# A change to a kernel

A Trainium2 kernel in Tile. Each change is traced through the code before it is run; then its result is given, and at the end why.

## The inputs

From the reference program:

~~~python
D_MODEL = 1024
BATCH = 1
SEQ = 512
DEPTH = 1
HEAD_DIM = 64
GRID_W = 64
NA_HEADS = 8
NA_WIN_ROWS = 8
NA_WIN_COLS = 16
NA_QCOL_BLOCK = 16
NA_KCOL_BLOCK = NA_QCOL_BLOCK + NA_WIN_COLS
DIL_CONFIGS = ((128, 1), (512, 4), (2048, 16))
DIL_HEADS_PER_GROUP = 4
DIL_N_GROUPS = len(DIL_CONFIGS)
DIL_QBLOCK = 64
ROT_DIM = HEAD_DIM // 4
ROPE_THETA = 500000.0
NA_WIDTH = NA_HEADS * HEAD_DIM
DIL_WIDTH = DIL_N_GROUPS * DIL_HEADS_PER_GROUP * HEAD_DIM
DIL_OUT_WIDTH = DIL_HEADS_PER_GROUP * HEAD_DIM
IN_WIDTH = 3 * NA_WIDTH + 3 * DIL_WIDTH + 2 * D_MODEL
PEER_HEADS = 8
PEER_NKEYS = 128
PEER_NEXPERTS = PEER_NKEYS * PEER_NKEYS
PEER_QDIM = 256
PEER_TOPK = 16
PEER_CHUNK = 256
PLE_DIM = 256
RMS_EPS = 1e-6
DEPTH_2 = 2
CHUNK = 64
N_EVEN = (DEPTH_2 + 1) // 2
N_ODD = DEPTH_2 // 2
DIFF_HEADS = 4
DIFF_HEAD_DIM = 64
DIFF_V_DIM = 2 * DIFF_HEAD_DIM
DIFF_WIDTH = DIFF_HEADS * DIFF_V_DIM
Q_BLOCK = 128
POOL_WINDOWS = (2, 4, 8, 16)
POOL_GROUPS = len(POOL_WINDOWS)
def setup_inputs(seed=0):
    out = dict(first_inputs(seed))
    for name, value in second_inputs(seed + 1).items():
        if name != "x":
            out[name + "_2"] = value
    return out
def setup_inputs(seed=0):
    import zlib
    import numpy as np
    out = dict(_drawn_inputs(seed))
    spreads = {}
    factors = {'qk_norm_dil': 2.931,
     'norm_ple': 3.419,
     'norm_final_2': 8.08,
     'ab_lambda_2': 3.387,
     'ab_subln_2': 5.201,
     'gla_b_gk_2': 3.288,
     'gla_norm_2': 27.522,
     'norm_ffn_2': 3.887}
    for name, (base, spread) in spreads.items():
        noise = np.random.default_rng([zlib.crc32(name.encode()), seed]).standard_normal(out[name].shape)
        drawn = base * np.exp(spread * noise) if base else spread * noise
        out[name] = jnp.asarray(drawn.astype(out[name].dtype))
    for name, factor in factors.items():
        out[name] = (out[name] * factor).astype(out[name].dtype)
    return out
~~~

## The kernel

This version passes the check below. Parts that the changes do not touch are left out, as marked.

~~~python
import math
from contextlib import ExitStack
import numpy as np
import concourse.bass as bass
import concourse.tile as tile
from concourse import mybir
F32 = mybir.dt.float32
F32R = mybir.dt.float32r
BF16 = mybir.dt.bfloat16
I32 = mybir.dt.int32
U32 = mybir.dt.uint32
AF = mybir.ActivationFunctionType
OP = mybir.AluOpType
AX = mybir.AxisListType
PSUM = bass.MemoryType.PSUM
D = 1024
T = 512
EPS = 1e-6
SUMS, SPREAD = 21, 24
AB_ORDER = [(w[0], int(w[1])) for w in "q0 k0 q1 k1 q2 k2 q3 k3 v0 v1 v2 v3 u3 u2 u1 u0".split()]
AB_OUT = [(w[0], int(w[1])) for w in "a0 a1 a2 a3 b3 b2 b1 b0".split()]
NEG = -1.0e30
class Net:
    def __init__(self, tc, ctx, a, units):
        self.tc, self.nc, self.a = tc, tc.nc, a
        P = lambda name, bufs, **k: ctx.enter_context(tc.tile_pool(name=name, bufs=bufs, **k))
# ... lines 27 to 42 left out
    def nm(self, s="t"):
        self.n_names += 1
        return f"{s}{self.n_names}"
    def psum(self, tag, shape=(128, 512)):
        bufs = {"mm": 2, "s": 2, "pt": 2, "o": 1, "n": 1}[tag]
        return self.ps.tile(list(shape), F32, tag=tag, bufs=bufs, name=self.nm(tag))
    def slot(self, s="t", dt=F32):
        return self.slots.tile([128, 512], dt, tag="slot", name=self.nm(s))
    def pairs(self, n, s):
        return [(self.slot(s, F32R), self.slot(s, F32R)) for _ in range(n)]
    def small(self, n, s="s"):
        return self.st.tile([128, n], F32, tag=f"small{n}", name=self.nm(s))
    def const(self, name, shape, dt=F32):
        return self.cpool.tile(list(shape), dt, tag=name, name=name)
    def load_const(self, name, eng):
        src = self.a[name]
        t = self.const("c_" + name, src.shape)
        eng.dma_start(t, src)
        return t
    def _load(self, eng=None):
        i = self.loaded
        if i < len(self.units):
            t = self.wraw.tile([128, 1024], F32, tag="raw", name=self.nm("raw"))[:, 0:self.units[i].shape[-1]]
            (eng or self.nc.sync).dma_start(t, self.units[i])
            self.raw[i] = t
        self.loaded += 1
    def _hi(self):
        i = self.hi_to
        if i < len(self.units):
            h = self.wsp.tile([128, 1024], F32R, tag="wh", name=self.nm("wh"), bufs=4)[:, 0:self.raw[i].shape[-1]]
            self.round_hi(h, self.raw[i], self.hi_eng)
            self.hl[i] = h
        self.hi_to += 1
    def _lo(self):
        i = self.lo_to
        if i < len(self.units):
            r, h = self.raw.pop(i), self.hl[i]
            l = self.wsp.tile([128, 1024], F32R, tag="wl", name=self.nm("wl"))[:, 0:r.shape[-1]]
            eng = self.nc.gpsimd if self.lo_eng == "pool" else self.nc.vector
            eng.tensor_tensor(l, r, h.bitcast(F32), OP.subtract)
            self.hl[i] = (h, l)
        self.lo_to += 1
    def round_hi(self, h, x, eng="act"):
        if eng == "act":
            self.nc.scalar.activation(h, x, AF.Copy)
        else:
            self.nc.vector.tensor_copy(h, x)
    def take(self):
        i = self.taken
        while self.lo_to <= i + 2:
            while self.hi_to <= self.lo_to:
                self._hi()
            self._lo()
        while self.hi_to <= i + 3:
            self._hi()
        while self.loaded <= i + 6:
            self._load()
        self.taken += 1
        return self.hl.pop(i)
    def later(self, f, n=1):
        def gen():
            yield n
            f()
        self.spawn(gen())
    def hilo(self, x, hi, lo, eng="act", lag=False):
        self.round_hi(hi, x, eng)
        f = lambda: self.nc.vector.tensor_tensor(lo, x, hi.bitcast(F32), OP.subtract)
        self.later(f) if lag else f()
    def act_tile(self):
        return self.hp.tile([128, 1024], F32R, tag="a", name=self.nm("a"))
    def halves(self, t):
        b = t.bitcast(BF16)
        return b[:, 0:1024], b[:, 1024:2048]
    def act_tiles(self, n):
        t = [self.act_tile() for _ in range(n)]
        return [(v[:, 0:512], v[:, 512:1024]) for v in t]
    def spawn(self, gen):
        self.chains.append([0, gen])
        self._step(self.chains[-1])
    def _step(self, ch):
        try:
            ch[0] = next(ch[1]) or 1
        except StopIteration:
            ch[0] = None
    def tick(self):
        for ch in list(self.chains) + self.launchers[:1]:
            ch[0] -= 1
            if ch[0] <= 0:
                self._step(ch)
        self.chains = [c for c in self.chains if c[0] is not None]
        self.launchers = [c for c in self.launchers if c[0] is not None]
    def drain(self):
        while self.chains or self.launchers:
            self.tick()
    def wait_for(self, d, i):
        def get():
            while i not in d:
                self.tick()
            return d[i]
        return get
    def launch(self, units, make, rate=1):
        def gen():
            for u in units:
                self.spawn(make(u))
                yield rate
        self.launchers.append([1, gen()])
    def mm3(self, ps, wh, wl, act, cols):
        K = len(act)
        for k in range(K):
            ah, al = act[k]() if callable(act[k]) else act[k]
            w = cols(wh, k)
            self.nc.tensor.matmul(ps, w, ah, start=(k == 0), stop=False)
            self.nc.tensor.matmul(ps, w, al, start=False, stop=False)
            self.nc.tensor.matmul(ps, cols(wl, k), ah, start=False, stop=(k == K - 1))
            self.counted()
    def counted(self):
        self.n_mm += 3
        self.mm_done += 3
        while self.timed and self.timed[0][0] <= self.mm_done:
            self.timed.pop(0)[1]()
        if self.n_mm >= 12:
            self.n_mm -= 12
            self.tick()
    def at(self, n, f):
        self.timed.append((self.mm_done + n, f))
        self.timed.sort(key=lambda e: e[0])
    def linear(self, act, n_tiles, evac):
        K = len(act)
# ... lines 171 to 183 left out
    def norm_begin(self, gain):
        self.gain = gain
        self.g_act = self.act_tiles(8)
        self.ss = self.cpool.tile([128, 512], F32, tag="ss", name=self.nm("ss"))
        self.lows = []
# ... lines 189 to 193 left out
        def lo():
            nc.vector.scalar_tensor_tensor(l, x, g, h.bitcast(F32), OP.mult, OP.subtract)
# ... lines 196 to 209 left out
    def norm_sums(self):
        ps = self.psum("n")
        for i in range(4):
            self.nc.tensor.matmul(ps[:, i:i + 1], self.ss[:, i * 128:(i + 1) * 128], self.ones[:, 0:1], start=True, stop=True)
        self.rtok = self.keep(4, "rtok")
        self.rsqrt(self.rtok, ps[:, 0:4], 1.0 / D)
        return self.expand(self.rtok)
    def norm_spread(self, e):
        self.rstd = self.cpool.tile([128, 512], F32, tag="rstd", name=self.nm("rstd"))
        self.nc.scalar.activation(self.rstd, self.spread_ps(e), AF.Copy)
    def norm_start(self, hook=None, sums=SUMS, spread=SPREAD):
        def first():
            e = self.norm_sums()
            if hook is not None:
                hook()
            self.at(spread, lambda: second(e))
        def second(e):
            self.norm_spread(e)
            pend, self.pend = self.pend, None
            for evac, c, ps in pend:
                evac(c, ps)
        self.pend = []
        self.at(sums, first)
    def expand(self, r):
        e = self.slot("sp")
        self.nc.vector.tensor_copy(e.rearrange("p (i n) -> p i n", i=4), r[:, :, None].to_broadcast([128, 4, 128]))
        return e
    def spread_ps(self, e):
        ps = self.psum("n")
        for i in range(4):
            self.nc.tensor.transpose(ps[:, i * 128:(i + 1) * 128], e[:, i * 128:(i + 1) * 128], self.ident)
        return ps
    def rsqrt(self, out, x, scale, eps=EPS):
        self.rsqrt_b(out, *self.rsqrt_a(x, scale, eps))
    def rsqrt_a(self, x, scale, eps=EPS):
        nc = self.nc
        n = x.shape[-1]
        v, y = self.small(n), self.small(n)
        nc.vector.tensor_scalar(v, x, scale, eps, OP.mult, OP.add)
        nc.scalar.activation(y, v, AF.Sqrt)
        return v, y
    def rsqrt_b(self, out, v, y):
        nc = self.nc
        nc.vector.reciprocal(y, y)
        nc.vector.tensor_tensor(v, v, y, OP.mult)
        nc.vector.tensor_tensor(v, v, y, OP.mult)
        nc.vector.tensor_scalar(v, v, -0.5, 1.5, OP.mult, OP.add)
        nc.vector.tensor_tensor(out, y, v, OP.mult)
    def keep(self, n, s):
        return self.cpool.tile([128, n], F32, tag=s, name=self.nm(s))
    def setup(self):
        nc = self.nc
        self.gains = self.load_const("gains", self.nc.sync)
        self.x = [self.xp.tile([128, 512], F32, tag="x", name=self.nm("x")) for c in range(8)]
        io = self.cpool.tile([128, 512], F32, tag="ss", name="io")[:, 0:128]
        nc.gpsimd.iota(io, pattern=[[1, 128]], base=0, channel_multiplier=-1, allow_small_or_imprecise_dtypes=True)
        for c in range(8):
            (nc.gpsimd if c % 2 else nc.sync).dma_start(self.x[c], self.a["x"][c])
# ... lines 268 to 275 left out
    def tok_major(self, ps, out=lambda t: t, in_=lambda t: t):
        t = self.slot("t")
        self.nc.scalar.activation(out(t), in_(ps), AF.Copy)
        yield 2
        pt = self.psum("pt")
        for j in range(4):
            self.nc.tensor.transpose(pt[:, j * 128:(j + 1) * 128], t[:, j * 128:(j + 1) * 128], self.ident)
        return pt
    def v_tok(self, ps, r, dst, out=lambda t: t, in_=lambda t: t):
        def chain():
            pt = yield from self.tok_major(ps, out, in_)
            v = dst()
            self.nc.vector.tensor_tensor(v.rearrange("p (i d) -> p i d", i=4), pt.rearrange("p (i d) -> p i d", i=4),
                                         r()[:, :, None].to_broadcast([128, 4, 128]), OP.mult)
        self.spawn(chain())
    def row_sums(self, ps, cols, sq, start=True, stop=True):
        for i in range(4):
            self.nc.tensor.matmul(ps[:, cols[i]:cols[i] + 1], sq[:, i * 128:(i + 1) * 128], self.ones[:, 0:1],
                                  start=start, stop=stop)
    def mix1(self, ctx):
        nc = self.nc
        self.slots = ctx.enter_context(self.tc.tile_pool(name="slot1", bufs=31))
        wk = ctx.enter_context(self.tc.tile_pool(name="wk1", bufs=3))
        gp = ctx.enter_context(self.tc.tile_pool(name="gp1", bufs=2))
        slot, pairs = self.slot, self.pairs
        t2x = lambda s: self.xp.tile([128, 512], F32, tag="x", name=self.nm(s))
        self.norm_begin(self.gains[:, 0:8])
        act = self.g_act
        for c in range(8):
            (h, l), g, x = act[c], self.gain[:, c:c + 1], self.x[c]
            nc.scalar.activation(h, x, AF.Copy, scale=g)
            nc.vector.scalar_tensor_tensor(l, x, g, h.bitcast(F32), OP.mult, OP.subtract)
            if c == 0:
                self._hi()
# ... lines 310 to 312 left out
        def squares():
            s2 = [self.ss, slot("ss2")]
            for c in range(8):
                sq = s2[c] if c < 2 else slot("sq")
                nc.scalar.activation(sq, self.x[c], AF.Square)
                if c >= 2:
                    nc.vector.tensor_tensor(s2[c % 2], s2[c % 2], sq, OP.add)
                if c == 1:
                    yield 1
            nc.vector.tensor_tensor(self.ss, self.ss, s2[1], OP.add)
# ... lines 323 to 328 left out
        def tables():
            yield 8
            R = rope.rearrange("p (o i d) -> p o i d", o=2, i=4)
            G = fg.rearrange("p (g d) -> p g d", g=3)
# ... lines 333 to 347 left out
        O = {"nat": (nat_out, nat_out), "na": (na_out, na_in), "res": (res_out, res_in)}
        rtok = {}
        def after0():
# ... lines 351 to 356 left out
            def chain():
                yield 4
                ps = self.psum("n")
                for v, name in enumerate(("na", "res")):
                    s2, = rtok[name]
                    for i in range(4):
                        nc.tensor.matmul(ps[:, v * 4 + i:v * 4 + i + 1], s2[:, i * 128:(i + 1) * 128],
                                         self.ones[:, 0:1], start=True, stop=True)
                r = self.keep(8, "rtok8")
                self.rsqrt(r, ps[:, 0:8], 1.0 / D)
                rtok["na"], rtok["res"] = r[:, 0:4], r[:, 4:8]
            self.spawn(chain())
        def qk_group(n, gi, order, table, dst):
            sums = gp.tile([128, n * 8], F32, tag="sums", name=self.nm("sums"))
            toks = {}
            orders = [order(c) for c in range(n)]
            def first(c, ps):
                pt = yield from self.tok_major(ps, *O[orders[c]])
                sq, x = slot("sq"), slot("xt")
                nc.scalar.activation(x, pt, AF.Copy)
                nc.scalar.activation(sq, pt, AF.Square)
                nc.vector.tensor_reduce(sums[:, c * 8:(c + 1) * 8], sq.rearrange("p (i d) -> p i d", d=64), AX.X, OP.add)
                toks[c] = x
                if c == n - 1:
                    self.spawn(factors())
            def factors():
# ... lines 383 to 389 left out
                nc.vector.tensor_tensor(sums, sums, rb, OP.mult)
                v, y = self.rsqrt_a(sums, 1.0 / 64)
                yield 1
                self.rsqrt_b(sums, v, y)
                nc.vector.tensor_tensor(sums, sums, rb, OP.mult)
                for c in range(n):
                    self.spawn(last(c))
                    yield 1
            def last(c):
# ... lines 399 to 401 left out
                if table is not None:
                    T_ = rt[:, table(c)]
# ... lines 404 to 420 left out
        def v_unit(order, dst):
            return lambda c, ps: self.v_tok(ps, lambda: rtok[order(c)], lambda: dst.setdefault(c, slot("V")), *O[order(c)])
# ... lines 423 to 433 left out
        def softmax_a(s, n):
            m = self.small(1)
            nc.vector.tensor_reduce(m, s, AX.X, OP.max, negate=True)
            z = self.small(1)
            nc.scalar.activation(s, s, AF.Exp, bias=m, accum_out=z)
            return z
        def softmax_b(s, z):
            nc.vector.reciprocal(z, z)
            nc.vector.tensor_scalar(s, s, z, None, OP.mult)
        def transposes(P, n):
            outs = []
            for b in range(0, n, 512):
                w = min(512, n - b)
                pt = self.psum("pt")
                for i in range(0, w, 128):
                    nc.tensor.transpose(pt[:, i:i + 128], P[:, b + i:b + i + 128], self.ident)
                PT = slot("PT")
                nc.scalar.activation(PT[:, :w], pt[:, :w], AF.Copy)
                outs.append(PT)
            return lambda i: outs[i // 4][:, (i % 4) * 128:(i % 4 + 1) * 128]
        def unit(A, n, Dd, ready=lambda u: True):
            def make(u):
                s, z = A(u)
                yield 1
                softmax_b(s, z)
                yield 1
                pt = transposes(s, n(u))
                yield 1
                while not ready(u):
                    yield 1
                Dd(u, pt)
            return make
# ... lines 466 to 469 left out
        def na_bias(h):
            if h < 8 and h not in bias_t:
                b = slot("bias"), slot("bias")
                nc.sync.dma_start(b[0], self.a["nab"][h][:, 0:512])
                nc.sync.dma_start(b[1][:, 0:384], self.a["nab"][h][:, 512:896])
                bias_t[h] = (b[0][:, 0:256], b[1][:, 0:384], b[1][:, 0:384], b[0][:, 256:512])
        def na_A(u):
# ... lines 477 to 483 left out
            nc.tensor.matmul(ps[:, :n], qn[hp][r, j * 128:(j + 1) * 128], kn[hp][r, kt0[j] * 128:kt0[j] * 128 + n],
                             start=True, stop=True)
            s = slot("S")[:, :n]
            nc.vector.scalar_tensor_tensor(s, ps[:, :n], 0.125, bias_t[h][j], OP.mult, OP.add)
            return s, softmax_a(s, n)
        def na_D(u, PT):
# ... lines 490 to 497 left out
            if j == 3 and hh == 1:
                hi, lo = o_na[hp] = self.act_tiles(1)[0]
                v = lambda t: t.rearrange("p (r c) -> p c r", r=8)
                src = acc.pop(hp).rearrange("p (c r) -> p c r", r=8)
                nc.scalar.activation(v(hi), src, AF.Copy)
                nc.vector.tensor_tensor(v(lo), src, v(hi.bitcast(F32)), OP.subtract)
        self.launch([(hp, j, hh) for hp in range(4) for hh in range(2) for j in range(4)],
                    unit(na_A, lambda u: nkt[u[1]] * 128, na_D))
        def d_A(u):
# ... lines 507 to 509 left out
            q = lambda g: qd[g * 2 + hp][w, r * 128:(r + 1) * 128]
            nc.tensor.matmul(pa, q(0), kd[hp][w, :], start=True, stop=True)
            for g in (1, 2):
                nc.tensor.matmul(pb[:, (g - 1) * 128:g * 128], q(g), kd[g * 2 + hp][w, r * 128:(r + 1) * 128],
                                 start=True, stop=True)
            s = wk.tile([128, 768], F32, tag="S", name=self.nm("S"))
            nc.vector.scalar_tensor_tensor(s[:, :512], pa, 0.125, mA[r], OP.mult, OP.add)
            nc.vector.scalar_tensor_tensor(s[:, 512:768], pb[:, :256], 0.125, mB, OP.mult, OP.add)
            return s, softmax_a(s, 768)
        def d_D(u, PT):
# ... lines 520 to 528 left out
            if r == 3 and hh == 1:
                hi, lo = o_dil[hp] = self.act_tiles(1)[0]
                v = lambda t: t.rearrange("p (m r) -> p r m", r=4)
                src = acc.pop(key).rearrange("p (r m) -> p r m", r=4)
                nc.scalar.activation(v(hi), src, AF.Copy)
                nc.vector.tensor_tensor(v(lo), src, v(hi.bitcast(F32)), OP.subtract)
        k_order = lambda c: "res" if c >= 2 else "nat"
        self.linear(act, 6, qk_group(6, 2, res, lambda c: 0, qd))
        self.linear(act, 6, qk_group(6, 3, k_order, lambda c: 1 if c >= 2 else 2, kd))
        def launch_d():
            while len(kd) < 6:
                yield 1
            self.launch([(hp, r, hh) for hp in range(2) for hh in range(2) for r in range(4)],
                        unit(d_A, lambda u: 768, d_D, lambda u: 4 + u[0] in VD), 2)
# ... lines 543 to 545 left out
        def evac_gate(c, ps):
            g = slot("g")
            nc.vector.tensor_tensor(g, ps, self.rstd, OP.mult)
            nc.scalar.activation(g, g, AF.Tanh, scale=0.5)
            gate[c] = g
# ... lines 551 to 553 left out
        def evac_na(c, ps):
            nc.vector.scalar_tensor_tensor(gate[c], gate[c], 1.0, ps, OP.add, OP.mult)
        def evac_dil(c, ps):
            g, g2 = gate[c], gate[c + 8]
            nc.vector.scalar_tensor_tensor(g2, g2, 1.0, ps, OP.add, OP.mult)
            nc.vector.tensor_tensor(g, g, g2, OP.add)
            mg.extend(self.act_tiles(1))
            if c < 7:
                self.hilo(g, *mg[c], lag=True)
            else:
                self.hilo(g, *mg[c], eng="dve")
        self.load_x()
        for c in range(8):
# ... lines 567 to 573 left out
    def peer(self, ctx, ns):
        nc = self.nc
        self.slots = ctx.enter_context(self.tc.tile_pool(name="slot2", bufs=21))
        big = ctx.enter_context(self.tc.tile_pool(name="big2", bufs=2))
        dram = ctx.enter_context(self.tc.tile_pool(name="dram2", bufs=1, space=bass.MemoryType.DRAM))
# ... lines 579 to 582 left out
        nc.scalar.dma_start(keys[:, 0:256], self.a["keys"])
        nc.gpsimd.iota(iota4, pattern=[[1, 128], [0, 4]], base=0, channel_multiplier=0, allow_small_or_imprecise_dtypes=True)
        nc.gpsimd.iota(io16, pattern=[[1, 16]], base=0, channel_multiplier=0, allow_small_or_imprecise_dtypes=True)
        hh = []
        def true_h():
            yield 6
            for c in range(8):
                hh.extend(self.act_tiles(1))
                h, l = hh[c]
                t = slot("th")
                nc.vector.scalar_tensor_tensor(t, self.x[c], self.gain[:, c:c + 1], self.rstd, OP.mult, OP.mult)
                self.hilo(t, h, l, lag=True)
                yield 2
        VI = [slot("VI") for _ in range(4)]
        U = [v.bitcast(U32) for v in VI]
        v_at = lambda i, half, h: i_at(VI, i, half, h)
        def i_at(t, i, half, h, base=0):
            b = base + half * 128 + h * 16
            return t[i][:, b:b + 16]
        done = []
        def top16(it):
            for v, ix, s, r in it:
                nc.vector.max(v[:, 0:8], s)
            for v, ix, s, r in it:
                nc.vector.max_index(ix[:, 0:8], v[:, 0:8], s)
            for v, ix, s, r in it:
                nc.vector.match_replace(r, v[:, 0:8], s, -3.0e38)
            for v, ix, s, r in it:
                nc.vector.max(v[:, 8:16], r)
            for v, ix, s, r in it:
                nc.vector.max_index(ix[:, 8:16], v[:, 8:16], r)
        def query(c, ps):
            h, half = divmod(c, 2)
            def chain():
                q = slot("q")
                nc.scalar.activation(q, ps, AF.Copy)
                yield 2
                pq = self.psum("pt")
                for i in range(4):
                    nc.tensor.matmul(pq[:, i * 128:(i + 1) * 128], q[:, i * 128:(i + 1) * 128],
                                     keys[:, half * 128:half * 128 + 128], start=True, stop=True)
                sc = slot("sc")
                nc.scalar.activation(sc, pq, AF.Copy)
                yield 1
                s2 = slot("sc2")
                for i0 in (0, 2):
                    it = []
                    for i in (i0, i0 + 1):
                        it.append((i_at(VI, i, half, h), i_at(U, i, half, h, 256), sc[:, i * 128:(i + 1) * 128],
                                   s2[:, i * 128:(i + 1) * 128]))
                    top16(it)
                    if i0 == 0:
                        yield 1
                done.append(c)
            self.spawn(chain())
        sel = {}
        def select(i):
# ... lines 640 to 644 left out
            SC, PO = sp[:, 0:128].rearrange("p (h s) -> p h s", h=8), sp.bitcast(U32)[:, 128:256].rearrange("p (h s) -> p h s", h=8)
# ... lines 646 to 661 left out
            g3 = g.rearrange("p (h s) -> p h s", h=8)
            nc.vector.tensor_tensor(g3, SC, SC[:, :, 0:1].to_broadcast([128, 8, 16]), OP.subtract)
            nc.scalar.activation(g, g, AF.Exp, scale=self.rtok[:, i:i + 1])
            q = slot("ab")
            qi = q.bitcast(I32)
            P = sp.bitcast(I32)[:, 128:256]
# ... lines 668 to 677 left out
            r = [f[:, k * 128:(k + 1) * 128] for k in range(4)]
            nc.vector.scalar_tensor_tensor(r[2], r[2], -12.0, r[0], OP.add, OP.subtract)
            nc.vector.tensor_tensor(r[3], r[3], r[1], OP.subtract)
            m = sp[:, 384:512]
            nc.vector.tensor_scalar(m, r[0], 4.0, None, OP.is_ge)
# ... lines 683 to 711 left out
            r = slot("gr")
            nc.vector.tensor_tensor(r[:, 0:128], pt[:, 256:384], o[:, 256:384], OP.subtract)
            nc.vector.tensor_copy(o[:, 384:512], r[:, 0:128])
            nc.vector.tensor_tensor(o[:, 512:640], r[:, 0:128], o[:, 384:512], OP.subtract)
            sel[i] = o
        TB = 32
        Gd = dram.tile([T // TB, 128, 128, TB], F32, name="Gd")
        ad = dram.tile([ns, 128, 512], F32, name="ad")
# ... lines 720 to 732 left out
        def build_g(i):
            o = sel[i]
            it = iota4.rearrange("p (i t) -> p i t", t=4)[:, None].to_broadcast([128, 2, 128, 4])
            for b in range(128 // TB):
                st = big.tile([128, 128, TB], F32, tag="big", name=self.nm("st"))
# ... lines 738 to 773 left out
        C = {}
        G = {}
        def load_g(g):
            G[g] = big.tile([128, T // TB, 8 * TB], F32, tag="big", name=self.nm("G"))
            for q in range(0, T // TB, 4):
                nc.gpsimd.dma_start(G[g][:, q:q + 4, :].rearrange("p b (i t) -> p b i t", t=TB),
                                    Gd[q:q + 4, :, g * 8:(g + 1) * 8, :].rearrange("b p i t -> p b i t"))
                yield 2
        def prepare(g):
            cs = self.act_tiles(8) if g % 2 == 0 else pairs(8, "C")
            C[g] = cs
            gt = G.pop(g)
            src = {}
            def fetch(k):
                if k < 8 and g * 8 + k < ns:
                    src[k] = slot("ar")
                    nc.gpsimd.dma_start(src[k], ad[g * 8 + k])
            fetch(0)
            fetch(1)
            for k in range(8):
# ... lines 794 to 802 left out
                nc.vector.tensor_tensor(v, v, gt[:, :, k * TB:(k + 1) * TB], OP.mult)
                self.hilo(a, *cs[k], lag=True)
        self.spawn(routing())
        def gelu(c, ps):
            a = slot("a")
            nc.scalar.activation(a, ps, AF.Gelu)
            if c < ns:
                nc.gpsimd.dma_start(ad[c], a)
            else:
                held[c] = a
        def up(c):
            self.linear(hh, 1, lambda _, ps: gelu(c, ps))
# ... lines 815 to 823 left out
        for g in range(16):
            last = g == 15
            def evac(c, ps):
                x = self.x[c]
                nc.vector.tensor_tensor(x, ps, x, OP.add)
                if last:
                    if c == 0:
                        self.norm_begin(self.gains[:, 16:24])
                    self.norm_chunk(c)
# ... lines 833 to 836 left out
            else:
                for k in range(2):
                    nc.scalar.dma_start(pT[k], self.a["p"][k])
                    self.hilo(pT[k], *pp[k])
            mine = [c for c in ups if c // 8 == g + 1]
            for c in range(8):
# ... lines 843 to 848 left out
    def linear_one(self, act, c, evac):
        self.linear(act, 1, lambda _, ps: evac(c, ps))
    def peer_units(self, ns):
        a = self.a
        u = [a["peer_w_query"][i] for i in range(16)] + [a["peer_u"][c] for c in range(ns)]
        for g in range(16):
            mine = [c for c in range(ns, 128) if c // 8 == g + 1]
            for c in range(8):
                if c < len(mine):
                    u.append(a["peer_u"][mine[c]])
                u.append(a["peer_v"][g * 8 + c])
        return u
# ... lines 861 to 865 left out
        def evac_p(c, ps):
            pw[c] = slot("pw")
            nc.scalar.activation(pw[c], ps, AF.Copy)
        self.at(SUMS, lambda: self.at(SPREAD, lambda e=self.norm_sums(): self.norm_spread(e)))
        self.linear(pp, 8, evac_p)
        def evac(c, ps):
            t, x = slot("t"), self.x[c]
            nc.vector.tensor_tensor(t, ps, self.rstd, OP.mult)
            nc.scalar.activation(t, t, AF.Tanh, scale=0.5)
            nc.vector.scalar_tensor_tensor(t, t, 1.0, pw[c], OP.add, OP.mult)
            nc.vector.scalar_tensor_tensor(x, t, 0.5, x, OP.mult, OP.add)
            if c == 0:
                self.norm_begin(self.gains[:, 24:32])
            self.norm_chunk(c)
        self.linear(act, 8, evac)
    def mix2(self, ctx):
        nc = self.nc
        self.slots = ctx.enter_context(self.tc.tile_pool(name="slot4", bufs=36))
# ... lines 884 to 893 left out
        def lam():
            l4 = lamv.rearrange("p (k d) -> p k d", k=4)
            nc.vector.tensor_tensor(lt[:, 0:128].rearrange("p (k d) -> p k d", k=2), l4[:, 0:4:2], l4[:, 1:4:2], OP.mult)
            e = self.small(2)
            nc.vector.tensor_reduce(e, lt[:, 0:128].rearrange("p (k d) -> p k d", k=2), AX.X, OP.add)
            nc.scalar.activation(e, e, AF.Exp)
            nc.vector.tensor_tensor(nlam, e[:, 1:2], e[:, 0:1], OP.subtract)
            nc.vector.tensor_scalar(nlam, nlam, -0.2, None, OP.add)
        q, k, V, acc = {}, {}, {}, {}
        out_a, out_b = {}, {}
        def scaled(dst, c, ps):
            t = slot("qk")
            if dst is q:
                nc.vector.scalar_tensor_tensor(t, ps, 0.125, self.rstd, OP.mult, OP.mult)
            else:
                nc.vector.tensor_tensor(t, ps, self.rstd, OP.mult)
            dst[c] = t
        def pool(g, ps):
# ... lines 912 to 914 left out
            def chain():
                s, sh = u, 1
                while sh < w:
                    yield 1
                    n = slot("ws")
                    nc.gpsimd.tensor_copy(n[:, 0:sh], s[:, 0:sh])
                    nc.gpsimd.tensor_tensor(n[:, sh:512], s[:, sh:512], s[:, 0:512 - sh], OP.add)
                    s, sh = n, sh * 2
                yield 1
                r = slot("r")
                nc.vector.tensor_tensor(s[:, 0:w - 1], s[:, 0:w - 1], inv[:, 0:w - 1], OP.mult)
                nc.vector.tensor_tensor(r[:, 0:w - 1], s[:, 0:w - 1], u[:, 0:w - 1], OP.subtract)
                nc.vector.scalar_tensor_tensor(r[:, w - 1:512], s[:, w - 1:512], 1.0 / w, u[:, w - 1:512], OP.mult, OP.subtract)
                yield 1
                p2 = self.psum("s")
                nc.tensor.matmul(p2, pw[:, g * 128:(g + 1) * 128], r, start=True, stop=True)
                out_b[g] = self.act_tiles(1)[0]
                h, l = out_b[g]
                nc.scalar.activation(h, p2, AF.Copy, scale=psc[:, g:g + 1])
                nc.vector.scalar_tensor_tensor(l, p2, psc[:, g:g + 1], h.bitcast(F32), OP.mult, OP.subtract)
            self.spawn(chain())
        def attend(u):
# ... lines 937 to 939 left out
            for m in range(2):
                r = slice(m * 64, m * 64 + 64)
                ps = self.psum("s")
                nc.tensor.matmul(ps[:, :n], q[h][r, i * 128:(i + 1) * 128], k[h][r, :n], start=True, stop=True)
                s = slot("S")
                nc.vector.tensor_tensor(ps[:, n - 128:n], ps[:, n - 128:n], mdiag, OP.add)
                mx, zz = self.small(1), self.small(1)
                nc.vector.tensor_reduce(mx, ps[:, :n], AX.X, OP.max, negate=True)
                nc.scalar.activation(s[:, :n], ps[:, :n], AF.Exp, bias=mx, accum_out=zz)
                S.append(s[:, :n])
                z.append(zz)
            yield 1
            nc.vector.reciprocal(z[1], z[1])
            nc.vector.reciprocal(z[0], z[0])
            nc.vector.tensor_tensor(z[1], z[1], nlam, OP.mult)
            nc.vector.tensor_scalar(S[1], S[1], z[1], None, OP.mult)
            nc.vector.scalar_tensor_tensor(S[0], S[0], z[0], S[1], OP.mult, OP.add)
            yield 1
            pt = self.psum("pt")
            for j in range(i + 1):
                nc.tensor.transpose(pt[:, j * 128:(j + 1) * 128], S[0][:, j * 128:(j + 1) * 128], self.ident)
            PT = slot("PT")
            nc.scalar.activation(PT[:, :n], pt[:, :n], AF.Copy)
            yield 1
            while h not in V:
                yield 1
            if h not in acc:
                acc[h] = self.psum("o")
            for j in range(i + 1):
                nc.tensor.matmul(acc[h][:, i * 128:(i + 1) * 128], V[h][:, j * 128:(j + 1) * 128],
                                 PT[:, j * 128:(j + 1) * 128], start=(j == 0), stop=(j == i))
            if i < 3:
                return
            o, sq = slot("o"), slot("sq")
            src = acc.pop(h)
            nc.scalar.activation(sq, src, AF.Square)
            nc.scalar.activation(o, src, AF.Copy)
            yield 1
            pn = self.psum("n")
            self.row_sums(pn, range(4), sq)
            r = self.small(4)
            self.rsqrt(r, pn[:, 0:4], 1.0 / (128 * 0.64), EPS / 0.64)
            e = self.expand(r)
            yield 1
            pn = self.spread_ps(e)
            nc.vector.scalar_tensor_tensor(o, o, sub, pn, OP.mult, OP.mult)
            out_a[h] = self.act_tiles(1)[0]
            self.hilo(o, *out_a[h], eng="dve")
        def attention():
            for h in range(4):
                while h not in k:
                    yield 1
                for i in range(4):
                    self.spawn(attend((h, i)))
                    yield 1
        self.norm_start()
        self.spawn(attention())
        v_unit = lambda c, ps: self.v_tok(ps, lambda: self.rtok, lambda: V.setdefault(c, slot("V")))
        for kind, n in AB_ORDER:
            f = {"q": lambda c, ps: scaled(q, c, ps), "k": lambda c, ps: scaled(k, c, ps), "v": v_unit, "u": pool}[kind]
            self.linear(act, 1, lambda _, ps, f=f, n=n: f(n, ps))
            if (kind, n) == ("k", 0):
                lam()
        self.residual([self.wait_for(out_a if n == "a" else out_b, i) for n, i in AB_OUT], self.gains[:, 32:40])
        self.drain()
    def gla_early(self):
        nc = self.nc
        w = self.slot("wk")
        nc.gpsimd.dma_start(w[:, 0:128], self.a["w_gk"])
        self.wk = self.const("wk", (128, 256), F32R)
        def split():
            yield 20
            nc.scalar.activation(self.wk[:, 0:128], w[:, 0:128], AF.Copy)
            nc.vector.tensor_tensor(self.wk[:, 128:256], w[:, 0:128], self.wk[:, 0:128].bitcast(F32), OP.subtract)
        self.spawn(split())
    def ffn(self, ctx, gain, name, out=None):
        nc = self.nc
        self.slots = ctx.enter_context(self.tc.tile_pool(name=name, bufs=36))
# ... lines 1018 to 1020 left out
        def up(g):
            hid[g] = self.act_tiles(8) if g % 2 == 0 else self.pairs(8, "hid")
            def evac(c, ps):
                t = slot("t")
                nc.vector.scalar_tensor_tensor(t, ps, 0.0, self.rstd, OP.max, OP.mult)
                nc.scalar.activation(t, t, AF.Square)
                if c < 7:
                    self.hilo(t, *hid[g][c], lag=True)
                else:
                    self.hilo(t, *hid[g][c])
            self.linear(act, 8, evac)
        def down(g):
            if g == 3:
                self.residual(hid[g], gain, last=gain is None)
            else:
                self.linear(hid[g], 8, lambda c, ps: nc.vector.tensor_tensor(self.x[c], ps, self.x[c], OP.add))
            del hid[g]
# ... lines 1038 to 1050 left out
    def ffn_units(self, i):
        w1, w2 = self.a[f"ffn_w1_{i}"], self.a[f"ffn_w2_{i}"]
        up = lambda g: [w1[g * 8 + c] for c in range(8)]
        down = lambda g: [w2[g * 8 + c] for c in range(8)]
        return up(0) + up(1) + down(0) + up(2) + down(1) + up(3) + down(2) + down(3)
    def gla(self, ctx):
        nc = self.nc
        self.slots = ctx.enter_context(self.tc.tile_pool(name="slot6", bufs=36))
# ... lines 1059 to 1079 left out
        def evac_low(_, ps):
            nc.vector.tensor_tensor(low[0:16], ps[0:16], self.rstd[0:16], OP.mult)
            self.spawn(decay())
        self.pend.append((evac_low, 0, ps))
        def decay():
            yield 1
            ab, mn = {}, {}
            for h in range(4):
                pg = self.psum("s")
                nc.tensor.matmul(pg, up[:, h * 128:(h + 1) * 128], low[0:16], start=True, stop=True)
                ab[h], mn[h] = slot("ab"), slot("mn")
                nc.scalar.activation(ab[h], pg, AF.Abs, bias=b_gk[:, h:h + 1])
                nc.vector.tensor_scalar(mn[h], pg, b_gk[:, h:h + 1], 0.0, OP.add, OP.min)
                yield 1
            for h in range(4):
                nc.scalar.activation(ab[h], ab[h], AF.Exp, scale=-1.0)
            for h in range(4):
                nc.scalar.activation(ab[h], ab[h], AF.Ln, bias=1.0)
            yield 1
            for h in range(4):
                nc.vector.tensor_tensor(mn[h], mn[h], ab[h], OP.subtract)
                B[h] = slot("B")
                nc.vector.tensor_tensor_scan(B[h], sm, mn[h], 0.0, OP.mult, OP.add)
                yield 1
        def head(h):
            while h not in B or h not in k:
                yield 1
            b, qh, kh = B[h], q[h], k[h]
            X16 = 1.0 / 16
            e = slot("e")
            nc.scalar.activation(e, b, AF.Exp, scale=X16)
            b3 = b.rearrange("p (c s) -> p c s", s=64)
            ebl[h] = self.keep(8, f"ebl{h}")
            nc.scalar.activation(ebl[h], b3[:, :, 63], AF.Exp, scale=X16)
            d = slot("d")
            d3 = d.rearrange("p (c s) -> p c s", s=64)
            nc.vector.tensor_tensor(d3, b3[:, :, 63:64].to_broadcast([128, 8, 64]), b3, OP.subtract)
            nc.scalar.activation(d, d, AF.Exp, scale=X16)
            yield 1
            qb[h] = slot("qb")
            nc.vector.tensor_tensor(qb[h], qh, e, OP.mult)
            nc.vector.tensor_tensor(d, d, kh, OP.mult)
            pd = self.psum("s")
            for i in range(4):
                s = slice(i * 128, (i + 1) * 128)
                nc.tensor.matmul(pd[:, s], kh[:, s], qh[:, s], start=True, stop=True)
            at[h] = slot("at")
            a3 = at[h].rearrange("p (i t) -> p i t", i=4)
            nc.vector.tensor_tensor(a3, pd.rearrange("p (i t) -> p i t", i=4),
                                    self.ident[:, None, :].to_broadcast([128, 4, 128]), OP.mult)
            yield 1
            pk = self.psum("pt")
            for i in range(4):
                s = slice(i * 128, (i + 1) * 128)
                nc.tensor.transpose(pk[:, s], d[:, s], self.ident)
            kT[h] = slot("kT")
            nc.scalar.activation(kT[h], pk, AF.Copy)
            for l in range(6):
                L = 32 >> l
                blk = lambda t: t.rearrange("p (n s) -> p n s", s=2 * L)
                n = 256 // L
                f, x = slot("f"), slot("x")
                mid = blk(b)[:, :, L - 1:L].to_broadcast([128, n, L])
                nc.vector.tensor_tensor(blk(f)[:, :, 0:L], mid, blk(b)[:, :, 0:L], OP.subtract)
                nc.vector.tensor_tensor(blk(f)[:, :, L:2 * L], blk(b)[:, :, L:2 * L], mid, OP.subtract)
                nc.scalar.activation(f, f, AF.Exp, scale=X16)
                yield 1
                nc.vector.tensor_tensor(blk(x)[:, :, 0:L], blk(f)[:, :, 0:L], blk(kh)[:, :, 0:L], OP.mult)
                nc.vector.tensor_tensor(blk(x)[:, :, L:2 * L], blk(f)[:, :, L:2 * L], blk(qh)[:, :, L:2 * L], OP.mult)
                yield 1
                pd = self.psum("s")
                for i in range(4):
                    s = slice(i * 128, (i + 1) * 128)
                    nc.tensor.matmul(pd[:, s], x[:, s], x[:, s], start=True, stop=True)
                nc.vector.copy_predicated(a3, mask(l)[:, None, :].to_broadcast([128, 4, 128]),
                                          pd.rearrange("p (i t) -> p i t", i=4))
# ... lines 1156 to 1164 left out
            for c in range(7):
                r = slice((c % 2) * 64, (c % 2) * 64 + 64)
                pu = self.psum("s")
                for hv in range(2):
                    nc.tensor.matmul(pu[:, hv * 128:(hv + 1) * 128], kT[h][r, (c // 2) * 128:(c // 2 + 1) * 128], v(c, hv),
                                     start=True, stop=True)
                if c % 2 == 0:
                    pair = slot("st")
                st[c + 1] = pair[:, (c % 2) * 256:(c % 2) * 256 + 256]
                if c == 0:
                    nc.vector.tensor_copy(st[1], pu[:, 0:256])
                else:
                    nc.vector.scalar_tensor_tensor(st[c + 1], st[c], ebl[h][:, c:c + 1], pu[:, 0:256], OP.mult, OP.add)
                if c % 2:
                    yield 1
            yield 1
            sqs, os_ = [], []
            for hv in range(2):
                po = self.psum("o")
                for c in range(8):
                    s = slice(c * 64, (c + 1) * 64)
                    nc.tensor.matmul(po[:, s], V[2 * h + hv][:, (c // 2) * 128:(c // 2 + 1) * 128], at[h][:, s],
                                     start=True, stop=(c == 0))
                    if c:
                        nc.tensor.matmul(po[:, s], st[c][:, hv * 128:(hv + 1) * 128], qb[h][:, s], start=False, stop=True)
                o, sq = slot("o"), slot("sq")
                nc.scalar.activation(o, po, AF.Copy)
                nc.scalar.activation(sq, po, AF.Square)
                os_.append(o)
                sqs.append(sq)
                if hv:
                    po_done.add(h)
                yield 1
            pn = self.psum("n")
            for i in range(4):
                for hv in range(2):
                    nc.tensor.matmul(pn[:, i:i + 1], sqs[hv][:, i * 128:(i + 1) * 128], self.ones[:, 0:1],
                                     start=(hv == 0), stop=(hv == 1))
            r = self.small(4)
            self.rsqrt(r, pn[:, 0:4], 1.0 / 256)
            e = self.expand(r)
            yield 1
            pn = self.spread_ps(e)
            for hv in range(2):
                nc.vector.scalar_tensor_tensor(os_[hv], os_[hv], gn[:, 2 * h + hv:2 * h + hv + 1], pn, OP.mult, OP.mult)
            del at[h], qb[h], kT[h], V[2 * h], V[2 * h + 1]
            oo[h] = os_
        def gate(c, ps):
            g, th = slot("g"), slot("th")
            nc.vector.tensor_tensor(g, ps, self.rstd, OP.mult)
            nc.scalar.activation(th, g, AF.Tanh, scale=0.5)
            def chain():
                yield 1
                nc.vector.scalar_tensor_tensor(g, th, 1.0, g, OP.add, OP.mult)
                while c // 2 not in oo:
                    yield 1
                nc.vector.tensor_tensor(g, g, oo[c // 2][c % 2], OP.mult)
                out[c] = self.act_tiles(1)[0]
                self.hilo(g, *out[c], lag=True)
            self.spawn(chain())
        def scaled(dst, h, ps, f):
            t = slot("qk")
            if f is None:
                nc.vector.tensor_tensor(t, ps, self.rstd, OP.mult)
            else:
                nc.vector.scalar_tensor_tensor(t, ps, f, self.rstd, OP.mult, OP.mult)
            dst[h] = t
        for h in range(4):
            self.linear(act, 1, lambda _, ps, h=h: scaled(q, h, ps, 128 ** -0.5))
            self.linear(act, 1, lambda _, ps, h=h: scaled(k, h, ps, None))
            self.spawn(head(h))
        vt = {}
        def new_v(c):
            if c % 2 == 0:
                vt[c // 2] = self.hp.tile([128, 1024], F32, tag="a", name=self.nm("V"))
            V[c] = vt[c // 2][:, (c % 2) * 512:(c % 2) * 512 + 512]
            return V[c]
        self.linear(act, 8, lambda c, ps: self.v_tok(ps, lambda: self.rtok, lambda: new_v(c)))
        self.linear(act, 8, gate)
        self.residual([self.wait_for(out, c) for c in range(8)], self.gains[:, 48:56], scale=0.5)
        self.drain()
    def final_chunk(self, c):
        nc = self.nc
        if c == 0:
            self.xg = {}
            self.ss = self.cpool.tile([128, 512], F32, tag="ss", name=self.nm("ss"))
            nc.scalar.activation(self.ss, self.x[c], AF.Square)
            return
        sq = self.slot("sq")
# ... lines 1254 to 1261 left out
    def final(self, out):
        nc = self.nc
        ps = self.psum("n")
        for k, t in enumerate((self.ss, self.sq)):
            for i in range(4):
                nc.tensor.matmul(ps[:, 4 * k + i:4 * k + i + 1], t[:, i * 128:(i + 1) * 128], self.ones[:, 0:1],
                                 start=True, stop=True)
        r, s = self.keep(4, "rtok"), self.small(4)
        nc.vector.tensor_copy(s, ps[:, 0:4])
        nc.vector.tensor_tensor(s, s, ps[:, 4:8], OP.add)
        self.rsqrt(r, s, 1.0 / D)
        pr = self.spread_ps(self.expand(r))
        rstd = self.slot("rstd")
# ... lines 1275 to 1282 left out
    def load_x(self):
        self.x = [self.xp.tile([128, 512], F32, tag="x", name=self.nm("x")) for c in range(8)]
        for c in range(8):
            self.nc.sync.dma_start(self.x[c], self.a["x"][c])
    def residual(self, act, gain, scale=None, last=False):
        nc = self.nc
        def evac(c, ps):
            x = self.x[c]
            if scale is None:
                nc.vector.tensor_tensor(x, ps, x, OP.add)
            else:
                nc.vector.scalar_tensor_tensor(x, ps, scale, x, OP.mult, OP.add)
            if last:
                self.final_chunk(c)
            else:
                if c == 0:
                    self.norm_begin(gain)
                self.norm_chunk(c)
        self.linear(act, 8, evac)
def w_units(w):
    K, N = w.shape
    n = 1024 // (K // 128)
    return np.ascontiguousarray(w.reshape(K // 128, 128, N // n, n).transpose(2, 1, 0, 3).reshape(N // n, 128, 1024))
def cols8(g):
    return g.reshape(-1, 128).T
def host(i):
# ... lines 1309 to 1320 left out
    o["qkg"] = np.stack([np.tile(v, 2) for v in (n[0], n[1], np.where(rot, f(1), d[0]), np.where(rot, f(1), d[1]))], 1)
    o["fg"] = np.tile(np.concatenate([d[0, :16], d[1, :16], d[1, :16]])[None], (128, 1))
# ... lines 1323 to 1359 left out
    o["lambda"] = np.tile(i["ab_lambda_2"][0].reshape(1, 256), (128, 1))
# ... lines 1361 to 1364 left out
    o["inv"] = np.tile((f(1) / np.arange(1, 17, dtype=f))[None], (128, 1))
# ... lines 1366 to 1378 left out
    for l in range(6):
        L = 32 >> l
# ... lines 1381 to 1384 left out
NS = 84
# ... lines 1386 to 1399 left out
def kernel(**inputs):
# ... lines 1401 to 1405 left out
    for n, v in arrays.items():
        feeds[f"in_{n}_dram"] = v
        aps[n] = nc.dram_tensor(f"in_{n}_dram", v.shape, mybir.dt.from_np(v.dtype), kind="ExternalInput").ap()
    out = nc.dram_tensor("out_0_dram", (8, 128, T), F32, kind="ExternalOutput").ap()
# ... lines 1410 to 1414 left out
~~~

## The check

Each version is built for the chip and then run in the instruction-level simulator with its race detector on. The run must end, and the outputs must be finite and agree with the reference within bounds. A version can fail by a data race, a semaphore race, a deadlock, NaN or inf, wrong values, a read of memory that it has not written, or a refusal by the build. The simulator fills memory that was never written with NaN and refuses most reads of bytes that still belong to an earlier tile. Tile gives a tile its slot at its first write; tiles of one tag take their slots in the order in which the code first writes them, while other ready work may be reordered; a deadlock over slots is found when the kernel is built.

## Change 1, to the kernel above

~~~diff
--- before.py
+++ after.py
@@ -978,7 +978,9 @@
             pn = self.psum("n")
             self.row_sums(pn, range(4), sq)
             r = self.small(4)
-            self.rsqrt(r, pn[:, 0:4], 1.0 / (128 * 0.64), EPS / 0.64)
+            t = self.rsqrt_a(pn[:, 0:4], 1.0 / (128 * 0.64), EPS / 0.64)
+            yield 1
+            self.rsqrt_b(r, *t)
             e = self.expand(r)
             yield 1
             pn = self.spread_ps(e)
@@ -1119,6 +1121,7 @@
             qb[h] = slot("qb")
             nc.vector.tensor_tensor(qb[h], qh, e, OP.mult)
             nc.vector.tensor_tensor(d, d, kh, OP.mult)
+            yield 1
             pd = self.psum("s")
             for i in range(4):
                 s = slice(i * 128, (i + 1) * 128)
@@ -1201,7 +1204,9 @@
                     nc.tensor.matmul(pn[:, i:i + 1], sqs[hv][:, i * 128:(i + 1) * 128], self.ones[:, 0:1],
                                      start=(hv == 0), stop=(hv == 1))
             r = self.small(4)
-            self.rsqrt(r, pn[:, 0:4], 1.0 / 256)
+            t = self.rsqrt_a(pn[:, 0:4], 1.0 / 256)
+            yield 1
+            self.rsqrt_b(r, *t)
             e = self.expand(r)
             yield 1
             pn = self.spread_ps(e)
@@ -1219,8 +1224,11 @@
                 while c // 2 not in oo:
                     yield 1
                 nc.vector.tensor_tensor(g, g, oo[c // 2][c % 2], OP.mult)
-                out[c] = self.act_tiles(1)[0]
-                self.hilo(g, *out[c], lag=True)
+                o = self.act_tiles(1)[0]
+                self.round_hi(o[0], g)
+                yield 1
+                nc.vector.tensor_tensor(o[1], g, o[0].bitcast(F32), OP.subtract)
+                out[c] = o
             self.spawn(chain())
         def scaled(dst, h, ps, f):
             t = slot("qk")
~~~

### Trace

1. The diff, hunk by hunk.
 - Hunk 1 (`attend`): `rsqrt` is split into `rsqrt_a`, one `yield 1`, and `rsqrt_b`. It touches PSUM tag `n` (1 buffer), tag `small4`, and a new local `t`.
 - Hunk 2 (`head`): `yield 1` is added between the two products and `pd = self.psum("s")`. It touches slots `qb`, `d`, `e`.
 - Hunk 3 (`head`): the same split as hunk 1, on `pn[:, 0:4]` with 1/256.
 - Hunk 4 (`gate`): `hilo(..., lag=True)` is written out as `round_hi`, `yield 1`, subtract. `out[c]` is now set after the subtract.

2. Hunk 1, values. `rsqrt` was `self.rsqrt_b(out, *self.rsqrt_a(x, scale, eps))`. The new text passes `pn[:, 0:4]`, `1.0 / (128 * 0.64)`, `EPS / 0.64` to `rsqrt_a` in the order (x, scale, eps). It returns `v, y`, and `self.rsqrt_b(r, *t)` receives (out, v, y). The arithmetic is identical, [128,4] throughout. `t` is a local of the generator instance, so another attend chain cannot overwrite it. The yield cannot mix heads.

3. Hunk 1, small4 slots. Question: does the gap let another chain take slots that `r` needs? First writes run v, y, then after one tick r, the same order as before within a chain. At r's first write both v and y are live, so three slots are needed at once. A second chain's pair in the gap would raise that to five. In `attend` only i = 3 reaches this code: `if i < 3: return`. `attention` spawns units (h, 0..3) one tick apart, so the i = 3 units of neighbouring heads are at least four ticks apart, and the gap is one tick. A bunching cause is `while h not in V`, where several chains could be released on one tick. V is made in the order v0..v3 by separate one-unit `linear` calls of 24 matmuls, and `counted` ticks every 12. That is two ticks between V units, still more than the one-tick gap. The pool's buffer count is in the lines left out. Two pairs therefore do not share the gap in these printed schedules.

4. Hunk 1, PSUM `n`. The first `pn` is written by `row_sums` and last read by `tensor_scalar(v, x, ...)` inside `rsqrt_a`, before the yield. The second `pn` comes from `spread_ps(e)`, later in code. If another chain takes `n` in the gap, its predecessor already has all its readers written, so the single buffer can be released. Nothing in `rsqrt_b` touches PSUM. The gap holds no bank.

5. Hunk 1, downstream. `out_a[h]` appears one tick later. The consumer is `self.wait_for(out_a ...)`, which runs `while i not in d: self.tick()`. Each tick advances the chain, so the wait ends. `hilo(..., eng="dve")` without lag writes both halves at once after `out_a[h]` is set, and no tick lies between them. `acc.pop(h)` precedes the change, so the one `o` buffer has the same readers as before.

6. Hunk 2. Before the yield `qb[h]` and `d` are written; after it `pd` reads `kh`, `qh`. These are locals (`b, qh, kh = B[h], q[h], k[h]`), so the dictionaries can change without effect. `d` is next read by the transpose into `pk`, already one yield later; it now lives one tick longer. `e` has its last reader in the `qb` product, before the yield. `pd` is taken after the yield, so no PSUM is held across it. `at[h]` is created one tick later. Its reader in the `po` loop belongs to the same generator and comes after, so it always exists.

7. Hunk 2, slot pressure. Question: could a one-tick stretch of `d`, `qb`, q, k and B use up the 36 slots of `slot6`? Printed tiles per head include q, k, B, qb, d, at, kT, then passing f, x, four `st` pairs, two o, two sq, e. Gate adds one g per c until `oo` exists, at most 8, plus th. A head lagging by one or two ticks lets about one more gate unit be emitted before `oo[h]`, since each unit spans two ticks. A full total cannot be formed because lines of `head` are left out, but growth is about two tiles. Head h's sum stage lies after `po_done.add(h)`, so the second new yield does not sit before that mark; whatever reads `po_done` is not printed.

8. Hunk 3. `rsqrt_a(pn[:, 0:4], 1.0 / 256)` takes the default eps, as `rsqrt` did. `pn` is again fully read before the yield. `e = self.expand(r)` follows `rsqrt_b` writing r, so r has a writer before its first read. Two heads in the one-tick gap would have to be at the same point. Each head passes two `po` loops with `yield 1` each, through the one-buffer tag `o`. Heads are spawned two units apart, though waits on B or V could draw them closer. Even then each pair's readers come one tick on. The left-out wait lines cannot settle the spacing completely. `t` here is not captured; `blk = lambda t:` has its own parameter.

9. Hunk 4, order of writes. Formerly `hilo` emitted `round_hi` and `later(f)` emitted the subtract one tick later, with `out[c]` set at once. Now `round_hi(o[0], g)` has default eng "act", an `AF.Copy` into the F32R half; after one tick `tensor_tensor(o[1], g, o[0].bitcast(F32), OP.subtract)` runs on VectorE. All three operands are in SBUF, shapes [128,512], the same operands as in `hilo`. `out[c] = o` follows both writes, so `mm3`, which fetches `ah, al = act[k]()`, cannot emit a matmul on the low half before its writer. This closes an ordering that earlier rested on ticks.

10. Hunk 4, names and liveness. `o` is assigned inside `chain`, so local to it; `g` is still the enclosing gate's own and is read by the subtract, so its slot is kept until then. Tile `a` gets its slot at `round_hi`, at the same place in the code as before, only moved by the heads' delay. Trip c = 0: waits for `oo[0]`, makes tile, yields, publishes. c = 7: waits for `oo[3]`, and `residual`'s getter ticks until key 7 exists. A tick steps a chain whose counter reaches 0, so the yield of 1 returns at the next tick. No endless loop.

11. Hunk 4, engines. ScalarE writes o[0], VectorE reads it: a cross-engine edge Tile tracks through the tile's access history. The Trainium skill's VectorE page warns that same-engine read-after-write needs a wait as well; here the `g` product and the subtract on VectorE touch one tracked tile, so that edge is drawn too.

12. Weighing. No value, operand, bank or index changes; every moved read has its writer earlier in code. The riskiest new access is `rsqrt_b(r, *t)` taking a `small4` slot after a tick, closed for attend by the four-tick spawn and two-tick V spacing, less fully for `head`. The remaining risk is a build deadlock over slots from the later heads. The forecast is a pass.

Verdict before the run: it passes the check (chance of passing: 87 in 100).

### Result

The version passed the check.

## Why change 1 passed

A near version read memory that it had not written, or went out of bounds:

~~~text
RuntimeError: Attempt to read data for sbuf tensor a4133_23359 (id: 3170) accessed memory that's potentially conflicting with
  - V3977_22559 (line 1244, 
~~~

From that version to this one:

~~~diff
--- before.py
+++ after.py
@@ -1225,6 +1225,9 @@
                     yield 1
                 nc.vector.tensor_tensor(g, g, oo[c // 2][c % 2], OP.mult)
-                out[c] = self.act_tiles(1)[0]
-                self.hilo(g, *out[c], lag=True)
+                o = self.act_tiles(1)[0]
+                self.round_hi(o[0], g)
+                yield 1
+                nc.vector.tensor_tensor(o[1], g, o[0].bitcast(F32), OP.subtract)
+                out[c] = o
             self.spawn(chain())
         def scaled(dst, h, ps, f):
~~~

The easiest place to break was the low half of the gated activation in `gate`. In the near version `out[c] = self.act_tiles(1)[0]` publishes the tile at once, while `self.hilo(g, *out[c], lag=True)` leaves the subtract that writes the low half to a chain one tick later. `wait_for` returns as soon as the key exists, so `mm3` can emit `matmul(ps, w, al, ...)` before the writer of `al` is in the code.

Both halves are views of one "a" tile, so the tile already has its slot from `round_hi`, but the low half's bytes are still those of an earlier tile. The message says that: a read of an "a" tile conflicts with a "V" tile, and `new_v` allocates V tiles under the same tag "a".

The change sets `out[c] = o` after `nc.vector.tensor_tensor(o[1], g, o[0].bitcast(F32), OP.subtract)`. The key therefore appears only once both writes are emitted, and Tile orders the matmul behind them. That the reading instruction is this matmul is likely; the message as printed does not name it. The heads' added yields plausibly make `oo` late enough for `residual` to be waiting when the key appears.

On a chip. No chip run of this version is shown, and a pass in the simulator leaves that open.

The trace in hindsight. The forecast was right. Step 9 decided it: `out[c] = o` after both writes means no matmul on the low half precedes its writer. Step 7's "the second new yield does not sit before that mark" holds for the yield of hunk 3, but the yield of hunk 2 does precede `po_done.add(h)`; the step leaves that out rather than denying it. Steps 7 and 8 rested on left-out lines for slot totals and head spacing, and step 3 on an unprinted buffer count; the build's success settles that no slot deadlock follows. Step 12 ranked `rsqrt_b(r, *t)` as riskiest; the near run shows the riskier access was the low half read in `mm3`.

To carry over. When added yields delay a producer chain, check that a dictionary key polled by `wait_for` is set only after every half of the tile has its write emitted, or that no tick lies between setting the key and the last of those writes; a lagged second write can come after the consumer's read.
